# A change to a kernel

A Trainium2 kernel in Tile for eight cores. Each change is traced through the code before it is run; then its result is given, and at the end why.

## The inputs

From the reference program:

~~~python
D_MODEL = 1024
BATCH = 1
SEQ = 256
DEPTH = 2
EPS = 1e-6
POOL_WINDOWS = (2, 4, 8, 16)
N_POOL_GROUPS = len(POOL_WINDOWS)
POOL_GROUP_DIM = D_MODEL // N_POOL_GROUPS
HEAD_DIM = 64
HEADS_PER_GROUP = D_MODEL // HEAD_DIM
DILATED_PATTERNS = ((128, 1), (512, 4), (2048, 16))
N_ATT_GROUPS = len(DILATED_PATTERNS)
N_HEADS_TOTAL = N_ATT_GROUPS * HEADS_PER_GROUP
Q_WIDTH = N_HEADS_TOTAL * HEAD_DIM
KV_WIDTH = 2 * Q_WIDTH
MERGED_WIDTH = HEADS_PER_GROUP * HEAD_DIM
QBLK = 128
NEG_INF = -1e30
N_BUCKETS = 32
MAX_EXACT = N_BUCKETS // 2
MAX_DISTANCE = 2048
D_FF_DENSE = ((8 * D_MODEL // 3 + 255) // 256) * 256
N_EXPERTS = 8
TOP_K = 2
D_FF_EXPERT = 7 * D_MODEL // 2
MOE_BLOCK = 256
N_A_LAYERS = DEPTH // 2
N_B_LAYERS = DEPTH - N_A_LAYERS
N_DENSE = (DEPTH + 1) // 2
N_MOE = DEPTH // 2
kernel_name = "yoco_pool_dilated_moe_hybrid"
_drawn_inputs = setup_float32
def setup_float32(seed: int = 0) -> dict:
    key = jax.random.key(0)
    ks = jax.random.split(key, 20)
    def nrm(k, shape, fan_in):
        return jax.random.normal(k, shape, jnp.float32) * (fan_in ** -0.5)
    def gain(k, shape):
        return 1.0 + 0.05 * jax.random.normal(k, shape, jnp.float32)
    return {
        "x": jax.random.normal(ks[0], (BATCH, SEQ, D_MODEL), jnp.float32),
        "a_norm": gain(ks[1], (N_A_LAYERS, D_MODEL)),
        "a_proj": nrm(ks[2], (N_A_LAYERS, N_POOL_GROUPS, POOL_GROUP_DIM, POOL_GROUP_DIM), POOL_GROUP_DIM),
        "a_scale": gain(ks[3], (N_A_LAYERS, D_MODEL)),
        "kv_norm": gain(ks[4], (D_MODEL,)),
        "w_kv": nrm(ks[5], (D_MODEL, KV_WIDTH), D_MODEL),
        "b_norm": gain(ks[6], (N_B_LAYERS, D_MODEL)),
        "w_q": nrm(ks[7], (N_B_LAYERS, D_MODEL, Q_WIDTH), D_MODEL),
        "w_o": nrm(ks[8], (N_B_LAYERS, MERGED_WIDTH, D_MODEL), MERGED_WIDTH),
        "rel_bias": 0.5 * jax.random.normal(ks[9], (N_BUCKETS, N_HEADS_TOTAL), jnp.float32),
        "ffn_norm": gain(ks[10], (DEPTH, D_MODEL)),
        "dense_w_gate": nrm(ks[11], (N_DENSE, D_MODEL, D_FF_DENSE), D_MODEL),
        "dense_w_up": nrm(ks[12], (N_DENSE, D_MODEL, D_FF_DENSE), D_MODEL),
        "dense_w_down": nrm(ks[13], (N_DENSE, D_FF_DENSE, D_MODEL), D_FF_DENSE),
        "moe_router": nrm(ks[14], (N_MOE, D_MODEL, N_EXPERTS), D_MODEL),
        "moe_w_gate": nrm(ks[15], (N_MOE, N_EXPERTS, D_MODEL, D_FF_EXPERT), D_MODEL),
        "moe_w_up": nrm(ks[16], (N_MOE, N_EXPERTS, D_MODEL, D_FF_EXPERT), D_MODEL),
        "moe_w_down": nrm(ks[17], (N_MOE, N_EXPERTS, D_FF_EXPERT, D_MODEL), D_FF_EXPERT),
        "final_norm": gain(ks[18], (D_MODEL,)),
    }
def setup_float32(seed=0):
    import zlib
    import numpy as np
    out = dict(_drawn_inputs(seed))
    spreads = {}
    factors = {'b_norm': 3.869}
    for name, (base, spread) in spreads.items():
        noise = np.random.default_rng([zlib.crc32(name.encode()), seed]).standard_normal(out[name].shape)
        drawn = base * np.exp(spread * noise) if base else spread * noise
        out[name] = __import__('jax').numpy.asarray(drawn.astype(out[name].dtype))
    for name, factor in factors.items():
        out[name] = (out[name] * factor).astype(out[name].dtype)
    return out
def setup_inputs():
    return {k: jnp.asarray(v).astype(jnp.bfloat16) for k, v in setup_float32(0).items()}
~~~

## The kernel

This version passes the check below. Parts that the changes do not touch are left out, as marked.

~~~python
import math
import numpy as np
import concourse.bass as bass
import concourse.tile as tile
from concourse import mybir
F32 = mybir.dt.float32
BF16 = mybir.dt.bfloat16
F16 = mybir.dt.float16
ACT = mybir.ActivationFunctionType
ALU = mybir.AluOpType
AX = mybir.AxisListType
NCORES = 8
D = 1024
S = 256
EPS = 1e-6
WINDOWS = (2, 4, 8, 16)
NEG = -1e30
FD = 352
FTS = ((0, 128), (128, 128), (256, 96))
FE = 3584
NF = 28
GROUPS = [list(range(8))]
ALL8 = ("core_a", "core_b", "hbm")
def input_shard_spec():
    return {
        "w_o": (None, ALL8, None),
        "dense_w_gate": (None, None, ALL8),
        "dense_w_up": (None, None, ALL8),
        "dense_w_down": (None, ALL8, None),
        "moe_w_gate": (None, ALL8, None, None),
        "moe_w_up": (None, ALL8, None, None),
        "moe_w_down": (None, ALL8, None, None),
    }
def _bf16(a):
    import ml_dtypes
    return np.ascontiguousarray(a).astype(ml_dtypes.bfloat16)
def _bucket(n):
    nf = np.maximum(n, 1).astype(np.float32)
    large = 16 + (np.log(nf / np.float32(16)) / np.float32(math.log(2048 / 16)) * np.float32(16)).astype(np.int32)
    large = np.minimum(large, 31)
    return np.where(n < 16, n, large)
C_ID, C_J, C_UT, C_SEL = 0, 128, 256, 384
NCST = 448
BAND_W = 160
def _constants():
    sel = np.zeros((128, 64), np.float32)
    for t in range(2):
        for q in range(16):
            sel[q::16, 32 * t + t * 16 + q] = 1.0
    band = np.zeros((128, 4, BAND_W), np.float32)
    s = np.arange(256)
    for g, w in enumerate(WINDOWS):
        full = np.zeros((256, 256), np.float32)
        for j in s:
            lo = max(j + 1 - w, 0)
            full[lo:j + 1, j] = w / (j + 1 - lo)
            full[j, j] -= w
        band[:, g, 0:128] = full[0:128, 0:128]
        band[:, g, 128:144] = full[128:256, 128:144]
        band[:, g, 144:160] = full[0:128, 128:144]
    oh = np.zeros((33, 3, 384), np.float32)
    delta = 255 - np.arange(384)
    for g, (w, dil) in enumerate(((128, 1), (512, 4), (2048, 16))):
        ok = (delta >= 0) & (delta % dil == 0) & (delta // dil <= w // dil)
        b = _bucket(np.maximum(delta, 0))
        for u in range(384):
            oh[b[u] if ok[u] else 32, g, u] = 1.0
    return sel.astype(np.float16), band.astype(np.float16), _bf16(oh)
def kernel(tc, ins, outs):
    nc = tc.nc
    V, A, PE, G, SP = nc.vector, nc.scalar, nc.tensor, nc.gpsimd, nc.sync
    out = outs[0]
    pid = nc.partition_id()
    cst_np, band_np, oh_np = _constants()
    cst_d = nc.inline_tensor(cst_np, name="kcst")
    band_d = nc.inline_tensor(band_np, name="kband")
    oh_d = nc.inline_tensor(oh_np, name="koh")
    tev_d = nc.dram_tensor("tev_scratch", [2, 3, 384], BF16)
    CAP = 84
    EXTRA = (256 - CAP) // 2
    SYNC = mybir.DependencyInfo(mybir.DependencyClass.Sync, mybir.DependencyReason.DATA)
    import contextlib
    with contextlib.ExitStack() as es:
        wpool = es.enter_context(tc.sbuf_pool(name="wpool", bufs=1))
        pers = es.enter_context(tc.sbuf_pool(name="pers", bufs=1))
        psum = es.enter_context(tc.psum_pool(name="ps", bufs=6))
        psr = es.enter_context(tc.psum_pool(name="psr", bufs=1))
        def bank(dt=F32):
            if dt is F32:
                return psum.tile([128, 512], F32, tag="b", name="b")
            return psum.tile([128, 1024], F16, tag="b", name="bh")
        mg = [wpool.tile([128, 8, 512], BF16, name=f"mg{i}") for i in range(7)]
        mu = [wpool.tile([128, 8, 512], BF16, name=f"mu{i}") for i in range(6)]
        early = wpool.tile([128, 4096], BF16, name="early", tag="mu6")
        cst = pers.tile([128, NCST], F16, name="cst")
        ident = cst[:, C_ID:C_ID + 128]
        gbc = pers.tile([32, 1024], BF16, name="gbc", tag="gbc")
        nhalf = pers.tile([128, 8], F32, name="nhalf")
        gains = pers.tile([128, 4, 8], F32, name="gains")
        resid = [psr.tile([32, 512], F32, name=f"resid{h}") for h in range(2)]
        rt32 = pers.tile([128, 8, 8], F32, name="rt32")
        V.memset(nhalf[:], -0.5)
        invw = pers.tile([128, 8], F32, name="invw")
        for g in range(4):
            V.memset(invw[:, 2 * g:2 * g + 2], 1.0 / WINDOWS[g])
        zz = pers.tile([128, 512], BF16, name="zz")
        V.memset(zz[:], 0.0)
        ones = pers.tile([128, 128], F16, name="ones")
        V.memset(ones[:], 1.0)
        iota = pers.tile([128, 256], F16, name="iota")
        dist = pers.tile([128, 2, 128], F16, name="dist")
        G.iota(dist[:, 0, :], pattern=[[1, 128]], base=0, channel_multiplier=-1, allow_small_or_imprecise_dtypes=True)
        G.iota(dist[:, 1, :], pattern=[[1, 128]], base=-127, channel_multiplier=1, allow_small_or_imprecise_dtypes=True)
        V.tensor_scalar(cst[:, C_ID:C_ID + 128], dist[:, 0, :], 0.0, None, ALU.is_equal)
        V.tensor_scalar(cst[:, C_J:C_J + 128], dist[:, 1, :], 0.0, None, ALU.is_equal)
        cstl = V.tensor_scalar(cst[:, C_UT:C_UT + 128], dist[:, 0, :], 0.0, None, ALU.is_ge)
        heavy = []
        def weight_dma(out, in_, depth=4):
            ins_ = SP.dma_start(out=out, in_=in_)
            if len(heavy) >= depth:
                tc.add_manual_dep(ins_.ins, heavy[-depth].ins.name, SYNC, reason="bounded backlog")
            heavy.append(ins_)
        def rstd(ss, n, name, pool):
            ms = pool.tile([ss.shape[0], n], F32, name=name + "_ms")
            V.scalar_tensor_tensor(ms[:], ss[:, :, 0], EPS, ss[:, :, 1], ALU.add, ALU.add)
            r = pool.tile([ss.shape[0], n], F32, name=name + "_r")
            G.tensor_tensor(r[:], ms[:], nhalf[0:ss.shape[0], 0:n], ALU.pow)
            return r
        def exchange_partials(part, recv):
            with tc.collective(replica_groups=GROUPS, shared_outs=[recv[:]], sems=1) as cc:
                inc = cc.remote_dma_broadcast_einops(
                    recv[:], part[:], remote_sem=cc.sems[0], rearrange="R (S p) t f -> S (R p) t f")
                cc.wait_inc(cc.sems[0], inc, acquire=[recv[:]])
        def gather_rows(src, dst):
            with tc.collective(replica_groups=GROUPS, shared_outs=[dst[:]], sems=1) as cc:
                inc = cc.remote_dma_broadcast_einops(
                    dst[:], src[:], remote_sem=cc.sems[0], repeat="R (t p) f -> S (R p) t f",
                    sizes={"t": 2, "p": 16})
                cc.wait_inc(cc.sems[0], inc, acquire=[dst[:]])
        def add_received(recv):
            for hf in range(2):
                for t in range(2):
                    mm = PE.matmul(resid[hf][:], lhsT=cst[:, C_SEL + 32 * t:C_SEL + 32 * t + 32],
                                   rhs=recv[:, t, hf * 512:(hf + 1) * 512], start=False, stop=(t == 1),
                                   skip_group_check=True)
            return mm
        def square_sums(ss, pool):
            sq = pool.tile([32, 2, 512], BF16, name="rsq", tag="y")
            for hf in range(2):
                A.activation(sq[:, hf, :], resid[hf][:], ACT.Square, scale=1.0 / 32, accum_out=ss[:, 0, hf:hf + 1])
        def keep_warm(n, after=None):
            with (tc.issue_after(after.ins) if after is not None else contextlib.nullcontext()):
                wb = bank()
                for _ in range(n):
                    PE.matmul(wb[:], lhsT=zz[:, 0:128], rhs=zz[:], start=True, stop=True)
        def buf_e(name):
            return pers.tile([128, 2, 1024], F16, name=name, tag="E4")
        def buf_f(name, dt=F16):
            return pers.tile([128, 2, 1024], dt, name=name, tag="F4")
        with tc.sbuf_pool(name="front", bufs=1) as fr:
            wq = fr.tile([128, 8, 3, 128], BF16, name="wq")
            wk = fr.tile([128, 8, 3, 128], BF16, name="wk")
            wv = fr.tile([128, 8, 3, 128], BF16, name="wv")
            sa_cm = tc.sbuf_pool(name="sa", bufs=1)
            sa = sa_cm.__enter__()
            warm = sa.tile([128, 1], F32, name="warm")
            A.activation(warm[:], nhalf[:, 0:1], ACT.Sqrt, scale=-1.0)
            x = sa.tile([128, 2, 1024], BF16, name="x")
            for t in range(2):
                SP.dma_start(out=x[:, t, :], in_=ins["x"][0, t * 128:(t + 1) * 128, :])
            grow = sa.tile([32, 128], BF16, name="grow")
            gsrc = [ins["a_norm"][0], ins["ffn_norm"][0], ins["kv_norm"][:], ins["b_norm"][0]]
            for i, src in enumerate(gsrc):
                (A if i < 3 else G).dma_start(out=grow[8 * i:8 * i + 8, :], in_=src.rearrange("(t p) -> t p", p=128))
            band = sa.tile([128, 4, BAND_W], F16, name="band")
            A.dma_start(out=cst[:, C_SEL:C_SEL + 64], in_=cst_d[:, :])
            SP.dma_start(out=band[:], in_=band_d[:, :, :])
            proj = sa.tile([128, 8, 256], BF16, name="proj", tag="C4")
            SP.dma_start(out=proj[:], in_=ins["a_proj"][0].rearrange("g (c p) d -> p (g c) d", p=128))
            sbc = early[:, 2304:3328]
            srow = sa.tile([1, 1024], BF16, name="srow")
            G.dma_start(out=srow[:], in_=ins["a_scale"][0:1, :])
            frow = pers.tile([1, 1024], BF16, name="frow")
            G.dma_start(out=frow[:], in_=ins["ffn_norm"][1:2, :])
            oh = early[0:33, 0:1152].rearrange("p (a b) -> p a b", a=3)
            SP.dma_start(out=oh, in_=oh_d[:, :, :])
            relx = sa.tile([33, 3, 2], BF16, name="relx")
            V.memset(relx[32:33, :, :], NEG)
            dg = sa.tile([128, 8, FD], BF16, name="dg")
            du = sa.tile([128, 8, FD], BF16, name="du")
            for w, nm in ((dg, "dense_w_gate"), (du, "dense_w_up")):
                for q in range(2):
                    SP.dma_start(out=w[:, 4 * q:4 * q + 4, :], in_=ins[nm][0, q * 512:(q + 1) * 512, :].rearrange("(k p) f -> p k f", p=128))
            dd = sa.tile([128, 3, 1024], BF16, name="dd")
            SP.dma_start(out=dd[:, 0:2, :], in_=ins["dense_w_down"][0, 0:256, :].rearrange("(k p) f -> p k f", p=128))
            SP.dma_start(out=dd[0:96, 2, :], in_=ins["dense_w_down"][0, 256:352, :])
            tev = early[0:2, 1152:2304].rearrange("p (a b) -> p a b", a=3)
            for g in range(3):
                for q in range(2):
                    weight_dma(wq[:, 4 * q:4 * q + 4, g, :], ins["w_q"][0, q * 512:(q + 1) * 512, bass.ds(pid * 128 + g * 1024, 128)].rearrange("(k p) f -> p k f", p=128))
                for q in range(2):
                    weight_dma(wk[:, 4 * q:4 * q + 4, g, :], ins["w_kv"][q * 512:(q + 1) * 512, bass.ds(pid * 128 + g * 1024, 128)].rearrange("(k p) f -> p k f", p=128))
            for g in range(3):
                for q in range(2):
                    weight_dma(wv[:, 4 * q:4 * q + 4, g, :], ins["w_kv"][q * 512:(q + 1) * 512, bass.ds(pid * 128 + (g + 3) * 1024, 128)].rearrange("(k p) f -> p k f", p=128))
            wo = fr.tile([128, 1024], BF16, name="wo")
            weight_dma(wo[:], ins["w_o"][0])
            def load_gate_up(i, qs=range(4)):
                for q in qs:
                    for wt, nm in ((mg, "moe_w_gate"), (mu, "moe_w_up")):
                        weight_dma(wt[i][:, 2 * q:2 * q + 2, :],
                                   ins[nm][0, 0, q * 256:(q + 1) * 256, i * 512:(i + 1) * 512].rearrange("(k p) f -> p k f", p=128))
            keep_warm(11)
            ssx = sa.tile([128, 2, 2], F32, name="ssx")
            V.memset(ssx[:], 0.0)
            sqx = sa.tile([128, 2, 1024], F16, name="sqx", tag="A4")
            xn = fr.tile([128, 2, 1024], F16, name="xn", tag="D4")
            A.activation(sqx[:, 0, :], x[:, 0, :], ACT.Square, scale=1.0 / 32, accum_out=ssx[:, 0, 0:1])
            with tc.issue_after(cstl.ins):
                V.scalar_tensor_tensor(sqx[:, 1, 0:512], x[:, 1, 0:512], 1.0 / D, x[:, 1, 0:512], ALU.mult, ALU.mult,
                                       accum_out=ssx[:, 1, 0:1])
            A.activation(sqx[:, 1, 512:1024], x[:, 1, 512:1024], ACT.Square, scale=1.0 / 32, accum_out=ssx[:, 1, 1:2])
            mx = sa.tile([128, 2], F32, name="mx")
            V.scalar_tensor_tensor(mx[:], ssx[:, :, 0], EPS, ssx[:, :, 1], ALU.add, ALU.add)
            rs = sa.tile([128, 2], F32, name="rs")
            A.activation(rs[:], mx[:], ACT.Sqrt)
            rx = sa.tile([128, 2], F32, name="rx")
            V.reciprocal(rx[:], rs[:])
            G.iota(iota[:], pattern=[[1, 256]], base=1, channel_multiplier=0, allow_small_or_imprecise_dtypes=True)
            selx = fr.tile([128, 2, 32], F16, name="selx")
            G.memset(selx[:], 0.0)
            for g in range(3):
                G.dma_start(out=relx[0:32, g, :], in_=ins["rel_bias"][:, bass.ds(pid * 2 + g * 16, 2)])
            rtb = fr.tile([128, 8, 8], BF16, name="rtb")
            G.dma_start(out=rtb[:], in_=ins["moe_router"][0].rearrange("(p k) e -> p k e", k=8))
            grt = fr.tile([128, 8], BF16, name="grt")
            G.dma_start(out=grt[:], in_=ins["ffn_norm"][1].rearrange("(p k) -> p k", k=8))
            V.tensor_scalar(xn[:, 0, 0:512], x[:, 0, 0:512], rx[:, 0:1], None, ALU.mult)
            xa = A.activation(xn[:, 1, 0:512], x[:, 1, 0:512], ACT.Copy, scale=rx[:, 1:2])
            V.tensor_scalar(xn[:, 0, 512:1024], x[:, 0, 512:1024], rx[:, 0:1], None, ALU.mult)
            xl = V.tensor_scalar(xn[:, 1, 512:1024], x[:, 1, 512:1024], rx[:, 1:2], None, ALU.mult)
            gps = bank()
            PE.matmul(gps[:, 0:32], lhsT=grow[:], rhs=cst[0:32, C_ID:C_ID + 32], start=True, stop=True)
            sbps = [bank(), bank()]
            for hf in range(2):
                PE.matmul(sbps[hf][:], lhsT=ones[0:1, :], rhs=srow[:, hf * 512:(hf + 1) * 512], start=True, stop=True)
            gw = sa.tile([128, 8], F32, name="gw")
            with tc.issue_after(xl.ins):
                V.tensor_copy(gains[:].rearrange("p a b -> p (a b)"), gps[:, 0:32])
                V.tensor_tensor(gw[:], gains[:, 0, :], invw[:], ALU.mult)
                V.tensor_copy(sbc[:, 0:512], sbps[0][:])
            with tc.issue_after(xa.ins):
                A.copy(sbc[:, 512:1024], sbps[1][:])
            projs = fr.tile([128, 8, 256], F16, name="projs")
            gq = fr.tile([128, 8], F32, name="gq")
            with tc.issue_after(xl.ins):
                V.tensor_scalar(gq[:], gains[:, 3, :], 0.125, None, ALU.mult)
                for g in range(4):
                    V.tensor_tensor(projs[:, 2 * g:2 * g + 2, :], proj[:, 2 * g:2 * g + 2, :],
                                    sbc[:, g * 256:(g + 1) * 256].unsqueeze(1).to_broadcast([128, 2, 256]), ALU.mult)
            pooledT = fr.tile([128, 8, 256], F16, name="pooledT")
            for b in range(4):
# ... lines 263 to 274 left out
            hg = sa.tile([128, 8, 256], F16, name="hg", tag="C4")
            sqh = sa.tile([128, 8, 256], BF16, name="sqh", tag="A4")
# ... lines 277 to 290 left out
            hdn = sa.tile([128, 3, 256], F16, name="hdn")
            rh = sa.tile([128, 256], F32, name="rh")
            gu = {}
            def gate_up(i, parts=(0, 1)):
                f0, fw = FTS[i]
                gu.setdefault(i, {})
                for j in parts:
                    w = (dg, du)[j]
                    ps_ = gu[i][j] = bank()
                    for k in range(8):
                        PE.matmul(ps_[0:fw, 0:256], lhsT=w[:, k, f0:f0 + fw], rhs=hg[:, k, :],
                                  start=(k == 0), stop=(k == 7))
            def act_mul(i):
                f0, fw = FTS[i]
                gp_, up_ = gu[i][0], gu[i][1]
                gs = sa.tile([128, 256], F32, name=f"gs{i}", tag="gs", bufs=2)
                V.tensor_tensor(gs[0:fw, :], gp_[0:fw, 0:256], rh[0:fw, :], ALU.mult)
                A.activation(gs[0:fw, :], gs[0:fw, :], ACT.Silu)
                V.tensor_tensor(hdn[0:fw, i, :], up_[0:fw, 0:256], gs[0:fw, :], ALU.mult)
            warm1 = sa.tile([128, 1], F32, name="warm1")
# ... lines 311 to 316 left out
            mh = sa.tile([128, 2], F32, name="mh")
            V.tensor_scalar(mh[:], ssp[:, 0:2], 1.0 / D, EPS, ALU.mult, ALU.add)
            rcol = sa.tile([128, 2], F32, name="rcol")
            G.tensor_tensor(rcol[:], mh[:], nhalf[:, 0:2], ALU.pow)
            diag = sa.tile([128, 2, 128], F16, name="diag")
# ... lines 322 to 334 left out
            part = fr.tile([128, 2, 1024], F16, name="part", tag="D4")
            recv = buf_e("recv")
            dps = [[bank(), bank()], [bank(), bank()]]
            for i, (f0, fw) in enumerate(FTS):
                for t in range(2):
                    for hf in range(2):
# ... lines 341 to 350 left out
            pm = fr.tile([128, 8, 2, 16], F16, name="pm")
            pview = pooledT[:].rearrange("p c (t s) -> p c t s", t=2)
            V.tensor_copy(pm[:], pview[:, :, :, bass.ds(pid * 16, 16)])
            for t in range(2):
                V.tensor_copy(selx[:, t, 16 * t:16 * t + 16], cst[:, bass.ds(pid * 16, 16)])
            tps = []
            with tc.issue_after(dlast.ins):
                for hf in range(2):
                    for t in range(2):
                        PE.matmul(resid[hf][:], lhsT=selx[:, t, :], rhs=x[:, t, hf * 512:(hf + 1) * 512],
                                  start=(t == 0), stop=False, skip_group_check=True)
                    for g in (2 * hf, 2 * hf + 1):
                        for cc in range(2):
                            PE.matmul(resid[hf][:, (g % 2) * 256:(g % 2 + 1) * 256], lhsT=pm[:, 2 * g + cc, :, :].rearrange("p a b -> p (a b)"),
                                      rhs=projs[:, 2 * g + cc, :], start=False, stop=False, skip_group_check=True)
                for g in range(3):
                    tps.append(bank())
                    tlast = PE.matmul(tps[g][0:2, 0:384], lhsT=relx[:, g, :], rhs=oh[:, g, :], start=True, stop=True)
            keep_warm(3, tlast)
            wqs, wks, wvs = (w[:].bitcast(F16) for w in (wq, wk, wv))
            with tc.issue_after(vlast.ins):
                for k in range(8):
                    wkl = V.tensor_scalar(wks[:, k, :, :], wk[:, k, :, :], gains[:, 2, k:k + 1], None, ALU.mult)
            with tc.issue_after(wkl.ins):
                for g in range(3):
                    V.tensor_copy(tev[:, g, :], tps[g][0:2, 0:384])
            SP.dma_start(out=tev_d[:, :, :], in_=tev)
            load_gate_up(0, range(2))
            bfl = fr.tile([128, 2, 3, 256], BF16, name="bfl")
            for hh in range(2):
                src = tev_d[hh, :, :]
                SP.dma_start(out=bfl[:, hh, :, :], in_=bass.AP(src.tensor, hh * 1152, [[1, 128], [384, 3], [1, 256]]))
            mu.append(wpool.tile([128, 8, 512], BF16, name="mu6", tag="mu6"))
            load_gate_up(0, range(2, 4))
            for i in range(1, 7):
                load_gate_up(i)
            with tc.issue_after(alast.ins):
                for k in range(8):
                    A.activation(wqs[:, k, :, :], wq[:, k, :, :], ACT.Copy, scale=gq[:, k:k + 1])
# ... lines 390 to 393 left out
            h2 = sc.tile([32, 1024], F16, name="h2")
# ... lines 395 to 399 left out
            cc1_cm.__exit__(None, None, None)
            with tc.issue_after(h2c.ins):
                V.tensor_tensor(rt32[:], rtb[:], grt[:].unsqueeze(2).to_broadcast([128, 8, 8]), ALU.mult)
                for k in range(8):
                    V.tensor_scalar(wvs[:, k, :, :], wv[:, k, :, :], gains[:, 2, k:k + 1], None, ALU.mult)
            with tc.issue_after(added.ins):
                gps2 = [bank(), bank()]
                for hf in range(2):
# ... lines 408 to 411 left out
            hnT = sc.tile([128, 8, 256], F16, name="hnT")
            for b in range(2):
                tpp = bank(F16)
                for di in range(4):
                    d = 4 * b + di
                    for t in range(2):
                        PE.transpose(tpp[:, di * 256 + t * 128:di * 256 + (t + 1) * 128], hx[:, t, d * 128:(d + 1) * 128], ident)
                dst = hnT[:, 4 * b:4 * b + 4, :].rearrange("p a b -> p (a b)")
                V.tensor_copy(dst[:, 0:512], tpp[:, 0:512])
                V.tensor_copy(dst[:, 512:1024], tpp[:, 512:1024])
            ss2 = sc.tile([128, 2, 2], F32, name="ss2")
            V.memset(ss2[:], 0.0)
            sq2 = sc.tile([128, 2, 1024], BF16, name="sq2")
            for t in range(2):
                A.activation(sq2[:, t, :], hx[:, t, :], ACT.Square, scale=1.0 / 32, accum_out=ss2[:, t, 0:1])
            r2 = rstd(ss2, 2, "r2", sc)
            diag2 = sc.tile([128, 2, 128], F16, name="diag2")
            for t in range(2):
                V.tensor_scalar(diag2[:, t, :], ident, r2[:, t:t + 1], None, ALU.mult)
            qT = sc.tile([128, 3, 256], F16, name="qT")
            kT = sc.tile([128, 3, 256], F16, name="kT")
            vt = sc.tile([128, 2, 384], F16, name="vt")
            rh2 = sc.tile([128, 256], F32, name="rh2")
            def bias_mm(dst, t, hh, g0, g1):
                w = (t + 1) * 128
                PE.matmul(dst[:, 0:(g1 - g0) * w], lhsT=cst[:, C_J:C_J + 128], rhs=bfl[:, hh, g0:g1, 256 - w:256],
                          start=True, stop=False, skip_group_check=True)
            def qk_mm(dst, o, t, hh, g):
                hs = slice(64 * hh, 64 * hh + 64)
                w = (t + 1) * 128
                PE.matmul(dst[:, o:o + w], lhsT=qT[hs, g, t * 128:(t + 1) * 128], rhs=kT[hs, g, 0:w], start=False, stop=True,
                          skip_group_check=True)
            for g in range(3):
                qkp = []
                for w, dst in ((wqs, qT), (wks, kT)):
                    ps_ = bank()
                    for k in range(8):
                        PE.matmul(ps_[:, 0:256], lhsT=w[:, k, g, :], rhs=hnT[:, k, :], start=(k == 0), stop=(k == 7))
                    qkp.append((dst[:, g, :], ps_[:, 0:256]))
                    if g == 1 and w is wqs:
                        rbp2 = bank()
# ... lines 453 to 457 left out
                if g == 0:
                    qk0 = qkp
                else:
                    for qk in qkp:
                        V.tensor_tensor(qk[0], qk[1], rh2[:], ALU.mult)
            qklast = nc.cur_bb.bb.instructions[-1]
            lgA = [bank(), bank()]
            lgB = [bank(), bank()]
            for hh in range(2):
                bias_mm(lgA[hh], 1, hh, 0, 2)
                bias_mm(lgB[hh], 1, hh, 2, 3)
            for g in range(3):
                for hh in range(2):
                    qk_mm(lgB[hh] if g == 2 else lgA[hh], 0 if g == 2 else 256 * g, 1, hh, g)
            llast = nc.cur_bb.bb.instructions[-1]
            with tc.issue_after(llast):
                vps = []
                for t in range(2):
                    vp = bank()
                    for k in range(8):
                        PE.matmul(vp[:, 0:384], lhsT=hnT[:, k, t * 128:(t + 1) * 128],
                                  rhs=wvs[:, k, :, :].rearrange("p a b -> p (a b)"), start=(k == 0), stop=(k == 7))
                    vps.append(vp)
                lg0 = [bank(), bank()]
                for hh in range(2):
                    bias_mm(lg0[hh], 0, hh, 0, 3)
                    for g in range(3):
                        qk_mm(lg0[hh], g * 128, 0, hh, g)
            units = [(1, 0), (1, 1), (0, 0), (0, 1)]
            Ps = {}
            sums = {}
            def softmax_front(t, hh):
                tiles = [lgA[hh][:, 0:512], lgB[hh][:, 0:256]] if t == 1 else [lg0[hh][:, 0:384]]
                nm2 = sc.tile([128, 2], F32, name=f"nm{t}{hh}")
                for i, lg in enumerate(tiles):
                    last = V.tensor_reduce(nm2[:, i:i + 1], lg, AX.X, ALU.max, negate=True)
                nmx = nm2[:, 0:1]
                if t == 1:
                    nm1 = sc.tile([128, 1], F32, name=f"nmx{t}{hh}")
                    last = V.tensor_tensor(nm1[:], nm2[:, 0:1], nm2[:, 1:2], ALU.min)
                    nmx = nm1[:]
                P = sc.tile([128, 768], F16, name=f"P{t}{hh}")
                psm = sc.tile([128, 2], F32, name=f"psm{t}{hh}")
                o = 0
                for i, lg in enumerate(tiles):
                    A.activation(P[:, o:o + lg.shape[-1]], lg, ACT.Exp, bias=nmx, accum_out=psm[:, i:i + 1])
                    o += lg.shape[-1]
                Ps[t, hh] = P
                sums[t, hh] = psm
                return last
            def vchain(t, hh, prev):
                o = 768 if t == 1 else 384
                P, psm = Ps[t, hh], sums[t, hh]
                with (tc.issue_after(prev.ins) if prev is not None else contextlib.nullcontext()):
                    tot = psm[:, 0:1]
                    if t == 1:
                        pst = sc.tile([128, 1], F32, name=f"pst{t}{hh}")
                        V.tensor_tensor(pst[:], psm[:, 0:1], psm[:, 1:2], ALU.add)
                        tot = pst[:]
                    pri = sc.tile([128, 1], F32, name=f"pri{t}{hh}")
                    V.reciprocal(pri[:], tot)
                    return V.tensor_scalar(P[:, 0:o], P[:, 0:o], pri[:], None, ALU.mult)
# ... lines 520 to 534 left out
            oT = sc.tile([128, 256], F16, name="oT")
            ob = {}
            for t, hh in units:
                hs = slice(64 * hh, 64 * hh + 64)
                nk = t + 1
                P = Ps[t, hh]
# ... lines 541 to 543 left out
                PT = sc.tile([128, 768], F16, name=f"PT{t}{hh}", tag="PT", bufs=2)
# ... lines 545 to 554 left out
            part2 = fr.tile([128, 2, 1024], F16, name="part2", tag="D4")
# ... lines 556 to 562 left out
            ge = pers.tile([128, 2, 9], F32, name="ge")
# ... lines 564 to 570 left out
        with tc.sbuf_pool(name="back", bufs=1, reuse_waits="tile") as bk:
            WA, WB = 768, 256
            mdA = [bk.tile([128, 4, WA], BF16, name=f"mdA{i}") for i in range(7)]
            mdB = [bk.tile([128, 4, WB], BF16, name=f"mdB{i}") for i in range(7)]
# ... lines 575 to 583 left out
            h3 = bk.tile([32, 1024], F32, name="h3", tag="t4")
            h3g = bk.tile([32, 1024], F16, name="h3g", tag="h3g")
            identf = bk.tile([32, 32], F32, name="identf")
            V.tensor_copy(identf[:], cst[0:32, C_ID:C_ID + 32])
            ss3 = bk.tile([32, 1, 2], F32, name="ss3")
            sq3 = bk.tile([32, 2, 512], BF16, name="sq3", tag="y")
            def sq_act(hf):
                A.activation(sq3[:, hf, :], resid[hf][:], ACT.Square, scale=1.0 / 32, accum_out=ss3[:, 0, hf:hf + 1])
# ... lines 592 to 603 left out
            h3T = bk.tile([128, 8, 32], F32, name="h3T", tag="xsT")
# ... lines 605 to 608 left out
            gate = bk.tile([32, 9], F32, name="gate")
            top = bk.tile([32, 8], F32, name="top")
            V.max(top[:], lp[0:32, 0:8])
            nv1 = bk.tile([32, 1], F32, name="nv1")
            V.tensor_scalar(nv1[:], top[:, 0:1], r3[:], -1.0, ALU.mult, ALU.mult)
            ee = bk.tile([32, 8], F32, name="ee")
            A.activation(ee[:], lp[0:32, 0:8], ACT.Exp, bias=nv1[:], scale=r3[:])
            V.tensor_copy(gate[:, 8:9], r3[:])
            gm = bk.tile([32, 8], F32, name="gm")
            gsum = bk.tile([32, 1], F32, name="gsum")
            V.scalar_tensor_tensor(gm[:], lp[0:32, 0:8], top[:, 1:2], ee[:], ALU.is_ge, ALU.mult, accum_out=gsum[:])
            gri = bk.tile([32, 1], F32, name="gri")
            V.reciprocal(gri[:], gsum[:])
            V.tensor_scalar(gate[:, 0:8], gm[:], gri[:], None, ALU.mult)
            warm2 = bk.tile([32, 1], F32, name="warm2")
# ... lines 624 to 632 left out
            mk = bk.tile([128, 2], F16, name="mk")
            go = bk.tile([128, 2], F32, name="go")
# ... lines 635 to 638 left out
            key = bk.tile([128, 2], F32, name="key")
            V.tensor_tensor(key[:], cp[:, 0:2], mk[:], ALU.mult)
            keep_warm(4)
            fbc = pers.tile([32, 1024], BF16, name="fbc", tag="gbc")
            G.dma_start(out=frow[:], in_=ins["final_norm"][None, :])
            part3 = [bk.tile([128, 2, w], F16, name=f"part3{w}") for w in (WA, WB)]
            MX = max(CAP, EXTRA)
            gT = bk.tile([MX, 256], F16, name="gT")
            hm = bk.tile([128, NF, MX], F16, name="hm")
            y = bk.tile([MX, 1024], F16, name="y", tag="y")
            yT = bk.tile([128, 6, CAP], F16, name="yT", tag="t4")
            def select(P, lo, n, col):
                for t in range(2):
                    V.tensor_scalar(P[:, t, :], iota[:, lo:lo + n], key[:, t:t + 1], (ge[:, t, 8:9] if col else go[:, t:t + 1]), ALU.is_equal, ALU.mult)
            def gather_slots(Pm, xsT, n):
                for q in range(2):
                    xp = bank()
                    for di in range(4):
                        d = 4 * q + di
                        for t in range(2):
                            PE.matmul(xp[:, di * n:(di + 1) * n], lhsT=hx3[:, t, d * 128:(d + 1) * 128], rhs=Pm[:, t, :],
                                      start=(t == 0), stop=(t == 1))
                    (V.tensor_copy if q == 0 else A.copy)(xsT[:, 4 * q:4 * q + 4, :], xp[:, 0:4 * n].rearrange("p (a b) -> p a b", a=4))
            def gate_up(xsT, Pg, n, tag):
                for b in range(7):
# ... lines 664 to 670 left out
                    sg = bk.tile([128, 4 * MX], F16, tag="sg", name=f"sg{tag}{b}", bufs=2)
# ... lines 672 to 680 left out
            def extra_pass(lo, n, first):
                ex = pers.tile([128, 12, n], F16, name=f"ex{lo}", tag="E4")
# ... lines 683 to 701 left out
            Pm = bk.tile([128, 2, CAP], F16, name="Pm")
            Pg = bk.tile([128, 2, CAP], F16, name="Pg")
            xsT = bk.tile([128, 8, CAP], F16, name="xsT", tag="xsT")
# ... lines 705 to 713 left out
            warm3 = bk.tile([32, 1], F32, name="warm3")
            with tc.issue_after(silu.ins):
                A.activation(warm3[:], ones[0:32, 0:1], ACT.Sqrt)
            mka = bk.tile([128, 2, 8], F16, name="mka")
# ... lines 718 to 721 left out
            cmax = bk.tile([1, 1], F32, name="cmax")
            V.tensor_reduce(cmax[:], cnt[0:1, 0:8], AX.X, ALU.max)
            cnt_i = bk.tile([1, 1], mybir.dt.int32, name="cnt_i")
# ... lines 725 to 737 left out
            recv3_t = pers.tile([128, 2048], F16, name="recv3", tag="E4")
            def halves(r):
                return [v.rearrange("p (t f) -> p t f", t=2) for v in (r[:, 0:2 * WA], r[:, 2 * WA:2048])]
# ... lines 741 to 744 left out
            def send(hf):
                inc = cc.remote_dma_broadcast_einops(recv3[hf], part3[hf][:], remote_sem=cc.sems[hf],
                                                     rearrange="R (S p) t f -> S (R p) t f")
                cc.wait_inc(cc.sems[hf], inc, acquire=[recv3[hf]])
            def add3(hf):
                for c0, r, w, o in (((512, resid[1], 256, 0), (0, resid[0], 512, 0)) if hf == 0 else ((0, resid[1], 256, 256),)):
                    for t in range(2):
                        mm = PE.matmul(r[:, o:o + w], lhsT=cst[:, C_SEL + 32 * t:C_SEL + 32 * t + 32], rhs=recv3[hf][:, t, c0:c0 + w],
                                       start=False, stop=(t == 1), skip_group_check=True)
                return mm
            yp1 = bank()
            def down_b(f0, f1):
                for f in range(f0, f1):
                    mm = PE.matmul(yp1[0:n, 0:WB], lhsT=hm[:, f, 0:n], rhs=mdB[f // 4][:, f % 4, :], start=(f == 0), stop=(f == NF - 1),
                                   skip_group_check=True)
                return mm
            def scatter(dp, o, t, c0, w):
                return PE.matmul(dp[:, o:o + w], lhsT=gT[0:n, t * 128:(t + 1) * 128], rhs=y[0:n, c0:c0 + w], start=True, stop=True,
                                 skip_group_check=True)
# ... lines 764 to 790 left out
            ss4 = bk.tile([32, 4], F32, name="ss4")
            b4, s4, r4 = (bk.tile([32, 1], F32, name=nm) for nm in ("b4", "s4", "r4"))
            sq4 = bk.tile([32, 2, 512], BF16, name="sq4", tag="sq4")
            fo32 = bk.tile([32, 1024], F32, name="fo32", tag="t4")
            fo = bk.tile([32, 1024], BF16, name="fo", tag="h3g")
            def norm_half(hf):
                for i, r, o, c0, w in (((1, 1, 0, 512, 256), (0, 0, 0, 0, 512)) if hf == 0 else ((2, 1, 256, 768, 256),)):
                    with (tc.issue_after(al.ins) if i == 0 else contextlib.nullcontext()):
                        al = A.activation(sq4[:, r, o:o + w], resid[r][:, o:o + w], ACT.Square, scale=1.0 / 32, accum_out=ss4[:, i:i + 1])
                    if hf == 1:
                        A.activation(s4[:], ss4[:, 2:3], ACT.Sqrt, bias=b4[:])
                    with (tc.issue_after(vl.ins) if i == 0 else contextlib.nullcontext()):
                        vl = V.tensor_tensor(fo32[:, c0:c0 + w], resid[r][:, o:o + w], fbc[:, c0:c0 + w], ALU.mult)
                if hf == 0:
                    V.scalar_tensor_tensor(b4[:], ss4[:, 0:1], EPS, ss4[:, 1:2], ALU.add, ALU.add)
            def norm_end():
                V.reciprocal(r4[:], s4[:])
                V.tensor_scalar(fo[:, 0:640], fo32[:, 0:640], r4[:], None, ALU.mult)
                A.activation(fo[:, 640:1024], fo32[:, 640:1024], ACT.Copy, scale=r4[:])
            def share():
                with tc.collective(replica_groups=GROUPS, shared_outs=[fin], sems=2) as c:
                    incs = [c.remote_dma_broadcast_einops(fin[:, t, :], fo[16 * t:16 * t + 16, :], remote_sem=c.sems[t],
                                                          repeat="R p f -> S (R p) f") for t in range(2)]
                    for t in range(2):
                        c.wait_inc(c.sems[t], incs[t], acquire=[fin[:, t, :]])
# ... lines 816 to 826 left out
            with tc.If(nreg > CAP, preferred_fallthrough_block=False):
# ... lines 828 to 830 left out
                recv3_t = pers.tile([128, 2048], F16, name="recv3x", tag="E4")
# ... lines 832 to 843 left out
~~~

## The check

Each version is built for the chip and then run in the instruction-level simulator with its race detector on. The run must end, and the outputs must be finite and agree with the reference within bounds. A version can fail by a data race, a semaphore race, a deadlock, NaN or inf, wrong values, a read of memory that it has not written, or a refusal by the build. The simulator fills memory that was never written with NaN and refuses most reads of bytes that still belong to an earlier tile. Tile gives a tile its slot at its first write; tiles of one tag take their slots in the order in which the code first writes them, while other ready work may be reordered; a deadlock over slots is found when the kernel is built.

## Change 1, to the kernel above

~~~diff
--- before.py
+++ after.py
@@ -42,40 +42,26 @@
 C_ID, C_J, C_UT, C_SEL = 0, 128, 256, 384
 NCST = 448
 BAND_W = 160
+NOH = 129 + 64 + 16
+TEV = 384 + 128 + 32
 def _constants():
     sel = np.zeros((128, 64), np.float32)
     for t in range(2):
         for q in range(16):
             sel[q::16, 32 * t + t * 16 + q] = 1.0
-    band = np.zeros((128, 4, BAND_W), np.float32)
-    s = np.arange(256)
-    for g, w in enumerate(WINDOWS):
-        full = np.zeros((256, 256), np.float32)
-        for j in s:
-            lo = max(j + 1 - w, 0)
-            full[lo:j + 1, j] = w / (j + 1 - lo)
-            full[j, j] -= w
-        band[:, g, 0:128] = full[0:128, 0:128]
-        band[:, g, 128:144] = full[128:256, 128:144]
-        band[:, g, 144:160] = full[0:128, 128:144]
-    oh = np.zeros((33, 3, 384), np.float32)
-    delta = 255 - np.arange(384)
-    for g, (w, dil) in enumerate(((128, 1), (512, 4), (2048, 16))):
-        ok = (delta >= 0) & (delta % dil == 0) & (delta // dil <= w // dil)
-        b = _bucket(np.maximum(delta, 0))
-        for u in range(384):
-            oh[b[u] if ok[u] else 32, g, u] = 1.0
-    return sel.astype(np.float16), band.astype(np.float16), _bf16(oh)
+    deltas = np.concatenate([np.arange(128, -1, -1), np.arange(252, -1, -4), np.arange(240, -1, -16)])
+    oh = np.zeros((32, NOH), np.float32)
+    oh[_bucket(deltas), np.arange(NOH)] = 1.0
+    return sel.astype(np.float16), _bf16(oh)
 def kernel(tc, ins, outs):
     nc = tc.nc
     V, A, PE, G, SP = nc.vector, nc.scalar, nc.tensor, nc.gpsimd, nc.sync
     out = outs[0]
     pid = nc.partition_id()
-    cst_np, band_np, oh_np = _constants()
+    cst_np, oh_np = _constants()
     cst_d = nc.inline_tensor(cst_np, name="kcst")
-    band_d = nc.inline_tensor(band_np, name="kband")
     oh_d = nc.inline_tensor(oh_np, name="koh")
-    tev_d = nc.dram_tensor("tev_scratch", [2, 3, 384], BF16)
+    tev_d = nc.dram_tensor("tev_scratch", [2, TEV], BF16)
     CAP = 84
     EXTRA = (256 - CAP) // 2
     SYNC = mybir.DependencyInfo(mybir.DependencyClass.Sync, mybir.DependencyReason.DATA)
@@ -111,6 +97,9 @@
         dist = pers.tile([128, 2, 128], F16, name="dist")
         G.iota(dist[:, 0, :], pattern=[[1, 128]], base=0, channel_multiplier=-1, allow_small_or_imprecise_dtypes=True)
         G.iota(dist[:, 1, :], pattern=[[1, 128]], base=-127, channel_multiplier=1, allow_small_or_imprecise_dtypes=True)
+        n16 = pers.tile([128, 2, 16], F32, name="n16")
+        G.iota(n16[:, 0, :], pattern=[[1, 16]], base=1, channel_multiplier=0, allow_small_or_imprecise_dtypes=True)
+        G.iota(n16[:, 1, :], pattern=[[1, 16]], base=128, channel_multiplier=-1, allow_small_or_imprecise_dtypes=True)
         V.tensor_scalar(cst[:, C_ID:C_ID + 128], dist[:, 0, :], 0.0, None, ALU.is_equal)
         V.tensor_scalar(cst[:, C_J:C_J + 128], dist[:, 1, :], 0.0, None, ALU.is_equal)
         cstl = V.tensor_scalar(cst[:, C_UT:C_UT + 128], dist[:, 0, :], 0.0, None, ALU.is_ge)
@@ -174,7 +163,19 @@
                 (A if i < 3 else G).dma_start(out=grow[8 * i:8 * i + 8, :], in_=src.rearrange("(t p) -> t p", p=128))
             band = sa.tile([128, 4, BAND_W], F16, name="band")
             A.dma_start(out=cst[:, C_SEL:C_SEL + 64], in_=cst_d[:, :])
-            SP.dma_start(out=band[:], in_=band_d[:, :, :])
+            for g, w in enumerate(WINDOWS):
+                V.scalar_tensor_tensor(band[:, g, 0:128], dist[:, 0, :], float(w), cst[:, C_UT:C_UT + 128], ALU.is_lt, ALU.mult)
+            fac = sa.tile([128, 4, 16], F32, name="fac")
+            fix = sa.tile([128, 4, 16], F32, name="fix")
+            n16r = sa.tile([128, 16], F32, name="n16r")
+            V.reciprocal(n16r[:], n16[:, 0, :])
+            for g, w in enumerate(WINDOWS):
+                V.tensor_scalar(fac[:, g, :], n16r[:], float(w), 1.0, ALU.mult, ALU.max)
+            V.scalar_tensor_tensor(fix[:], fac[:], -1.0, band[:, :, 0:16], ALU.add, ALU.mult)
+            for g, w in enumerate(WINDOWS):
+                V.scalar_tensor_tensor(band[:, g, 0:128], ident, float(-w), band[:, g, 0:128], ALU.mult, ALU.add)
+            V.tensor_copy(band[:, :, 128:144], band[:, :, 0:16])
+            bandl = V.tensor_tensor(band[:, :, 0:16], band[:, :, 0:16], fix[:], ALU.add)
             proj = sa.tile([128, 8, 256], BF16, name="proj", tag="C4")
             SP.dma_start(out=proj[:], in_=ins["a_proj"][0].rearrange("g (c p) d -> p (g c) d", p=128))
             sbc = early[:, 2304:3328]
@@ -182,10 +183,9 @@
             G.dma_start(out=srow[:], in_=ins["a_scale"][0:1, :])
             frow = pers.tile([1, 1024], BF16, name="frow")
             G.dma_start(out=frow[:], in_=ins["ffn_norm"][1:2, :])
-            oh = early[0:33, 0:1152].rearrange("p (a b) -> p a b", a=3)
-            SP.dma_start(out=oh, in_=oh_d[:, :, :])
-            relx = sa.tile([33, 3, 2], BF16, name="relx")
-            V.memset(relx[32:33, :, :], NEG)
+            oh = early[0:32, 0:NOH]
+            SP.dma_start(out=oh, in_=oh_d[:, :])
+            relx = sa.tile([32, 3, 2], BF16, name="relx")
             dg = sa.tile([128, 8, FD], BF16, name="dg")
             du = sa.tile([128, 8, FD], BF16, name="du")
             for w, nm in ((dg, "dense_w_gate"), (du, "dense_w_up")):
@@ -194,7 +194,8 @@
             dd = sa.tile([128, 3, 1024], BF16, name="dd")
             SP.dma_start(out=dd[:, 0:2, :], in_=ins["dense_w_down"][0, 0:256, :].rearrange("(k p) f -> p k f", p=128))
             SP.dma_start(out=dd[0:96, 2, :], in_=ins["dense_w_down"][0, 256:352, :])
-            tev = early[0:2, 1152:2304].rearrange("p (a b) -> p a b", a=3)
+            tev = early[0:2, 1152:1152 + TEV]
+            G.memset(tev, NEG)
             for g in range(3):
                 for q in range(2):
                     weight_dma(wq[:, 4 * q:4 * q + 4, g, :], ins["w_q"][0, q * 512:(q + 1) * 512, bass.ds(pid * 128 + g * 1024, 128)].rearrange("(k p) f -> p k f", p=128))
@@ -216,7 +217,7 @@
             sqx = sa.tile([128, 2, 1024], F16, name="sqx", tag="A4")
             xn = fr.tile([128, 2, 1024], F16, name="xn", tag="D4")
             A.activation(sqx[:, 0, :], x[:, 0, :], ACT.Square, scale=1.0 / 32, accum_out=ssx[:, 0, 0:1])
-            with tc.issue_after(cstl.ins):
+            with tc.issue_after(bandl.ins):
                 V.scalar_tensor_tensor(sqx[:, 1, 0:512], x[:, 1, 0:512], 1.0 / D, x[:, 1, 0:512], ALU.mult, ALU.mult,
                                        accum_out=ssx[:, 1, 0:1])
             A.activation(sqx[:, 1, 512:1024], x[:, 1, 512:1024], ACT.Square, scale=1.0 / 32, accum_out=ssx[:, 1, 1:2])
@@ -229,12 +230,30 @@
             G.iota(iota[:], pattern=[[1, 256]], base=1, channel_multiplier=0, allow_small_or_imprecise_dtypes=True)
             selx = fr.tile([128, 2, 32], F16, name="selx")
             G.memset(selx[:], 0.0)
+            for g, w in enumerate(WINDOWS):
+                G.tensor_scalar(band[:, g, 144:160], n16[:, 1, :], float(w), None, ALU.is_lt)
             for g in range(3):
-                G.dma_start(out=relx[0:32, g, :], in_=ins["rel_bias"][:, bass.ds(pid * 2 + g * 16, 2)])
+                G.dma_start(out=relx[:, g, :], in_=ins["rel_bias"][:, bass.ds(pid * 2 + g * 16, 2)])
             rtb = fr.tile([128, 8, 8], BF16, name="rtb")
             G.dma_start(out=rtb[:], in_=ins["moe_router"][0].rearrange("(p k) e -> p k e", k=8))
             grt = fr.tile([128, 8], BF16, name="grt")
             G.dma_start(out=grt[:], in_=ins["ffn_norm"][1].rearrange("(p k) -> p k", k=8))
+            E1 = fr.tile([68, 256], F16, name="E1")
+            E2 = fr.tile([48, 256], F16, name="E2")
+            R1 = fr.tile([68, 2, 256], BF16, name="R1")
+            R2 = fr.tile([48, 2, 256], BF16, name="R2")
+            G.memset(E2[:], 0.0)
+            G.memset(R2[:], 0.0)
+            for E, R, nb, m0, wd in ((E1, R1, 64, 64, 4), (E2, R2, 16, 32, 16)):
+                q_ = sa.tile([m0 + wd, 2, 256], F16, name=f"q{wd}")
+                G.iota(q_[0:nb, 0, :].rearrange("p (a b) -> p a b", b=wd), pattern=[[1, nb], [0, wd]], base=1 - nb, channel_multiplier=1,
+                       allow_small_or_imprecise_dtypes=True)
+                G.iota(q_[:, 1, :].rearrange("p (a b) -> p a b", b=wd), pattern=[[0, nb], [1, wd]], base=m0, channel_multiplier=-1,
+                       allow_small_or_imprecise_dtypes=True)
+                G.tensor_scalar(E[0:nb, :], q_[0:nb, 0, :], 0.0, None, ALU.is_equal)
+                G.tensor_scalar(E[m0:m0 + wd, :], q_[m0:m0 + wd, 1, :], 0.0, None, ALU.is_equal)
+                for hh in range(2):
+                    G.tensor_scalar(R[m0:m0 + wd, hh, :], E[m0:m0 + wd, :], 1.0, -NEG, ALU.subtract, ALU.mult)
             V.tensor_scalar(xn[:, 0, 0:512], x[:, 0, 0:512], rx[:, 0:1], None, ALU.mult)
             xa = A.activation(xn[:, 1, 0:512], x[:, 1, 0:512], ACT.Copy, scale=rx[:, 1:2])
             V.tensor_scalar(xn[:, 0, 512:1024], x[:, 0, 512:1024], rx[:, 0:1], None, ALU.mult)
@@ -353,7 +372,7 @@
             V.tensor_copy(pm[:], pview[:, :, :, bass.ds(pid * 16, 16)])
             for t in range(2):
                 V.tensor_copy(selx[:, t, 16 * t:16 * t + 16], cst[:, bass.ds(pid * 16, 16)])
-            tps = []
+            OHS = (0, 129, 193, NOH)
             with tc.issue_after(dlast.ins):
                 for hf in range(2):
                     for t in range(2):
@@ -363,23 +382,25 @@
                         for cc in range(2):
                             PE.matmul(resid[hf][:, (g % 2) * 256:(g % 2 + 1) * 256], lhsT=pm[:, 2 * g + cc, :, :].rearrange("p a b -> p (a b)"),
                                       rhs=projs[:, 2 * g + cc, :], start=False, stop=False, skip_group_check=True)
+                tps = bank()
                 for g in range(3):
-                    tps.append(bank())
-                    tlast = PE.matmul(tps[g][0:2, 0:384], lhsT=relx[:, g, :], rhs=oh[:, g, :], start=True, stop=True)
+                    tlast = PE.matmul(tps[0:2, OHS[g]:OHS[g + 1]], lhsT=relx[:, g, :], rhs=oh[:, OHS[g]:OHS[g + 1]], start=True, stop=True)
             keep_warm(3, tlast)
             wqs, wks, wvs = (w[:].bitcast(F16) for w in (wq, wk, wv))
             with tc.issue_after(vlast.ins):
                 for k in range(8):
                     wkl = V.tensor_scalar(wks[:, k, :, :], wk[:, k, :, :], gains[:, 2, k:k + 1], None, ALU.mult)
             with tc.issue_after(wkl.ins):
-                for g in range(3):
-                    V.tensor_copy(tev[:, g, :], tps[g][0:2, 0:384])
-            SP.dma_start(out=tev_d[:, :, :], in_=tev)
+                for g, u in enumerate((127, 384, 512)):
+                    V.tensor_copy(tev[:, u:u + OHS[g + 1] - OHS[g]], tps[0:2, OHS[g]:OHS[g + 1]])
+            SP.dma_start(out=tev_d[:, :], in_=tev)
             load_gate_up(0, range(2))
-            bfl = fr.tile([128, 2, 3, 256], BF16, name="bfl")
-            for hh in range(2):
-                src = tev_d[hh, :, :]
-                SP.dma_start(out=bfl[:, hh, :, :], in_=bass.AP(src.tensor, hh * 1152, [[1, 128], [384, 3], [1, 256]]))
+            bfl = fr.tile([128, 2, 256], BF16, name="bfl")
+            T1 = fr.tile([64, 2, 64], BF16, name="T1")
+            T2 = fr.tile([16, 2, 16], BF16, name="T2")
+            src = tev_d[:, :]
+            for dst, o, n_, w in ((T1, 384, 64, 64), (T2, 512, 16, 16), (bfl, 0, 128, 256)):
+                SP.dma_start(out=dst[:], in_=bass.AP(src.tensor, o, [[1, n_], [TEV, 2], [1, w]]))
             mu.append(wpool.tile([128, 8, 512], BF16, name="mu6", tag="mu6"))
             load_gate_up(0, range(2, 4))
             for i in range(1, 7):
@@ -425,6 +446,9 @@
             for t in range(2):
                 A.activation(sq2[:, t, :], hx[:, t, :], ACT.Square, scale=1.0 / 32, accum_out=ss2[:, t, 0:1])
             r2 = rstd(ss2, 2, "r2", sc)
+            for T, R, nb, wd in ((T1, R1, 64, 4), (T2, R2, 16, 16)):
+                for hh in range(2):
+                    G.tensor_copy(R[0:nb, hh, :].rearrange("p (a b) -> p a b", b=wd), T[:, hh, :].unsqueeze(2).to_broadcast([nb, nb, wd]))
             diag2 = sc.tile([128, 2, 128], F16, name="diag2")
             for t in range(2):
                 V.tensor_scalar(diag2[:, t, :], ident, r2[:, t:t + 1], None, ALU.mult)
@@ -432,10 +456,11 @@
             kT = sc.tile([128, 3, 256], F16, name="kT")
             vt = sc.tile([128, 2, 384], F16, name="vt")
             rh2 = sc.tile([128, 256], F32, name="rh2")
-            def bias_mm(dst, t, hh, g0, g1):
+            def bias_mm(dst, o, t, hh, g):
                 w = (t + 1) * 128
-                PE.matmul(dst[:, 0:(g1 - g0) * w], lhsT=cst[:, C_J:C_J + 128], rhs=bfl[:, hh, g0:g1, 256 - w:256],
-                          start=True, stop=False, skip_group_check=True)
+                lhsT = cst[:, C_J:C_J + 128] if g == 0 else (E1, E2)[g - 1][:, t * 128:(t + 1) * 128]
+                rhs = bfl[:, hh, 256 - w:256] if g == 0 else (R1, R2)[g - 1][:, hh, 0:w]
+                PE.matmul(dst[:, o:o + w], lhsT=lhsT, rhs=rhs, start=True, stop=False, skip_group_check=True)
             def qk_mm(dst, o, t, hh, g):
                 hs = slice(64 * hh, 64 * hh + 64)
                 w = (t + 1) * 128
@@ -464,8 +489,8 @@
             lgA = [bank(), bank()]
             lgB = [bank(), bank()]
             for hh in range(2):
-                bias_mm(lgA[hh], 1, hh, 0, 2)
-                bias_mm(lgB[hh], 1, hh, 2, 3)
+                for g in range(3):
+                    bias_mm(lgB[hh] if g == 2 else lgA[hh], 0 if g == 2 else 256 * g, 1, hh, g)
             for g in range(3):
                 for hh in range(2):
                     qk_mm(lgB[hh] if g == 2 else lgA[hh], 0 if g == 2 else 256 * g, 1, hh, g)
@@ -480,8 +505,8 @@
                     vps.append(vp)
                 lg0 = [bank(), bank()]
                 for hh in range(2):
-                    bias_mm(lg0[hh], 0, hh, 0, 3)
                     for g in range(3):
+                        bias_mm(lg0[hh], g * 128, 0, hh, g)
                         qk_mm(lg0[hh], g * 128, 0, hh, g)
             units = [(1, 0), (1, 1), (0, 0), (0, 1)]
             Ps = {}
~~~

### Trace

1. The diff in order.
   - Constants: `band` and the [33,3,384] `oh` tables go; `oh` becomes [32, 209], `TEV` = 544, `tev_d` becomes [2, 544].
   - `n16`: a [128,2,16] F32 tile with two iotas on G.
   - `band` is built on V from `dist` and `cst`, with `fac`, `fix`, `n16r`. G fills columns 144:160.
   - `oh` and `tev` are new views of `early`; `relx` has 32 rows; G memsets `tev`.
   - `sqx` on V is now issued after `bandl`.
   - `E1`, `E2`, `R1`, `R2` and the `q_` tiles are built on G.
   - `tps` becomes one bank with three matmuls.
   - `tev` copies go to offsets 127, 384, 512; `bfl` shrinks to [128,2,256]; `T1`, `T2` are new.
   - G copies `T` into `R`.
   - `bias_mm` takes one group per call; the `lgA`, `lgB`, `lg0` loops change to match.

2. Does the computed `band` equal the table? `dist[p,j]` = j−p. `is_lt w` times `C_UT` (j−p ≥ 0) gives 1 inside the window. `fix` is (max(w/(j+1),1)−1) times that, for columns 0:16, then −w goes on the diagonal. For w=16, j=0: 1−16+15 = 0, and the table has 16/1−16 = 0. For w=4, j=2, p=1: 1+(4/3−1) = 4/3, as before. Columns 128:144 copy 0:16 before `fix` is added, matching full counts at j ≥ 128. Columns 144:160 use 128+c−p < w; c=0, p=127 gives 1, a hit for every w, as the table has. All bytes of the 160 columns are written. The values agree.

3. Can `issue_after(bandl.ins)` close a cycle? `bandl` needs `dist`, `n16`, `cst` and `band`, all from early iotas and earlier V work. None needs `ssx` or `x`, so no cycle exists here.

4. `tev` and the tables. `deltas` holds 129 values 128..0, then 64 values 252..0 step 4, then 16 values 240..0 step 16: 209 = `NOH`. The copies put 129 at 127:256, 64 at 384:448, 16 at 512:528; the rest stays NEG from `G.memset(tev, NEG)`, which precedes in program order over the same `early` bytes, so Tile orders it. The view ends at 1696, below `sbc` at 2304. For group 0, index u means delta 255−u; u=127 is 128 and u=255 is 0, with NEG outside, as the old mask had.

5. DRAM bounds of the reads. `bfl`: 0+127+544+255 = 926. `T1`: 384+63+544+63 = 1054. `T2`: 512+15+544+15 = 1086. The tensor has 1088 elements, so all stay inside. Each destination is fully written: [128,2,256], [64,2,64], [16,2,16].

6. Three `start=True` matmuls in the one `tps` bank: do they damage each other? Columns are 0:129, 129:193, 193:209. The Trainium skill's PSUM page says a first matmul clears the written bits of the whole 2 KiB bank, not the data. Nothing accumulates onto these columns afterwards, and V reads data, so they survive.

7. `E`/`R` contents. `E1` [68,256]: rows 0:64 and 64:68 are both written. Row b is 1 where b = 63 − q//4; rows 64+r are 1 where q%4 = r. `R1` rows 64:68 are (E−1)·1e30: 0 on matching residue, −1e30 elsewhere, finite in BF16. `R1` rows 0:64 come later from `T1` by `G.tensor_copy`. Index 63−qb+kb yields delta 4(qb−kb); kb > qb lands in NEG. `E2` has 48 rows, 0:16 and 32:48, gap 16:32 zeroed by the memsets in both `E2` and `R2`. Products with zero weights are 0·(−1e30), finite. Last query block qb=63, kb=0: index 0, delta 252. The factorisation is right.

8. Legality on G. Sources and targets are SBUF, starting at partitions 0, 32, 64; no PSUM. Does a G instruction read partitions another core wrote? `E[m0:m0+wd]` is written and then read on the same partitions, and Tile tracks the pairs, those of `q_` and of `R2`'s memset and later writes too. The F16 stationary operand with BF16 moving operand is the pairing of `C_J` with `bfl`. Contraction sizes match: 128/128, 68/68, 48/48.

9. Space: `bfl` falls from 3072 to 1024 bytes a partition; `E`, `R`, `T` add 3392, `q_` at most 2048. Growth is small and the pools are partly unseen.

10. Now `bias_mm` on `lgA`. Every call has `start=True, stop=False`. Before, one call `bias_mm(lgA[hh], 1, hh, 0, 2)` wrote columns 0:512 with one start. Now for hh=0:
    - g=0: columns 0:256 of `lgA[0]`, start. Bits of the bank cleared, then set on 0:256.
    - g=1: columns 256:512 of the same bank, start. Bits of the whole bank cleared, then set only on 256:512.
    - g=2: `lgB[0]` 0:256, its own bank.

    The same happens for hh=1. A [128,512] F32 tile is 2048 bytes, exactly one bank, and all four quadrants are written each time.

11. Question: does the following `qk_mm` still add to the group 0 bias? `qk_mm` has `start=False`. After step 10 the bits of columns 0:256 are clear while the bias data remains. The skill's PSUM page says such a matmul overwrites where the bit is clear, and warns that two accumulation groups open in one bank × quadrant cannot both use the clearing flag; no error is raised. So `qk_mm(lgA[0], 0, 1, 0, 0)` overwrites the bias. `qk_mm(lgA[0], 256, 1, 0, 1)` finds its bits set and adds properly.

12. Could a different PE order rescue it? With the group 0 bias first, it would need the group 0 `qk_mm` ahead of the group 1 `bias_mm`. The code writes all bias calls first, and their operands (`E1`, `R1`, from `T1`) come well ahead of the projections' rescaled `qT`, `kT`. `skip_group_check=True` removes an objection. Nothing printed makes the order reverse.

13. `lg0`: per g the order is bias start, qk add, then next g. When g=1 clears the bits, columns 0:128 are already complete. g=2 is the same. Those logits are right.

14. Effect: for query rows 128..255, both heads, group 0 columns 0:256 carry bare q·k with no relative bias and no mask. Query 128 then sees keys 129..255, and delta above 128 is also admitted. Values stay finite: exp with the row max subtracted. A third of the keys of half of the rows is wrong in the softmax, with `b_norm` scaled by 3.869 making logits large, so the attention output moves well beyond rounding.

15. Weighing: bands, tables, DRAM reads, `E`/`R` and G work close. The lost bias in `lgA` comes with the order written and yields no NaN, no race and no refusal. The forecast is finite but wrong output.

Verdict before the run: it gives wrong values (chance of passing: 4 in 100).

### Result

The version failed with a data race.

~~~text
concourse.bass_interp.WorkerRaceCondition: Worker process crashed during simulation: 1 (exit code 1), 2 (exit code 1), 3 (exit code 1), 4 (exit code 1), 5 (exit code 1), 6 (exit code 1), 7 (exit code 1), 8 (exit code 1)
Worker 1 raised bass_rust.PsumBankConflict: PSUM bank conflict (core 0): PE WRITE(b_783) and the earlier PE WRITE(b_783) both use PSUM bank 4, partitions 0-31, and nothing orders them: the earlier instruction is PE instruction #518 and engine PE is only synchronized with PE instructions through #506. PSUM collision: two Tensor Engine matmuls from different row tiles (stationary operands at SBUF partitions 0 and 64, tiling mode 64x128) write the same PSUM bank quadrant (partitions 0-127 and 0-127) without ordering. The PE array runs different row tiles of one tiling mode concurrently; on trn2 t [cut]
Prior Instruction I-789 :  PE Matmult wait:S[DVE_88]>=92 out=[dt.float32@b_783_set:[[512, 128], [1, 256]]] in=[dt.bfloat16@R2_274_set+256:[[512, 48], [1, 256]], dt.float16@E2_272_set+128:[[256, 48], [1, 128]]] start_tensor_calc=True stop_tensor_calc=False tile_size=(64, 128) tile_position=(0, 0) ldweights=False  layer=timed_kernel
Current Instruction I-795 :  PE Matmult out=[dt.float32@b_783_set:[[512, 128], [1, 256]]] in=[dt.float16@kT_714_set+49664:[[768, 64], [1, 256]], dt.float16@qT_713_set+49792:[[768, 64], [1, 128]]] start_tensor_calc=False stop_tensor_calc=True tile_size=(64, 128) tile_position=(64, 0) ldweights=False  update:S[PE_88]++1 layer=timed_kernel
Prior Instruction Traceback:
File "kernel.py", line 493, in kernel
bias_mm(lgB[hh] if g == 2 else lgA[hh], 0 if g == 2 else 256 * g, 1, hh, g)
File "kernel.py", line 463, in bias_mm
PE.matmul(dst[:, o:o + w], lhsT=lhsT, rhs=rhs, start=True, stop=False, skip_group_check=True)
~~~

## Trying a fix

The earlier write, I-789, is the change's `E2`/`R2` bias matmul: its 48 rows give `tile_size=(64, 128)` at row 0. The current write, I-795, is `qk_mm` with `hh` = 1: `kT`/`qT` partitions 64-127, row tile 64 of the same mode. Both write `b_783`, that is `lgB[1]`, and queue order alone does not separate two row tiles. The old bias contracted 128 rows. The repair must lift `E2`/`R2` above 64 rows; moving the residue rows from 32 to 64 gives 80, with the gap zeroed, and serves `lg0` too. `E1` has 68 already. Steps 10 and 11 found a second slip, hidden here: only the first bias of a bank may start, so `start=(o == 0)`; later ones overwrite cleared bits.

~~~diff
--- before.py
+++ after.py
@@ -240,10 +240,10 @@
             G.dma_start(out=grt[:], in_=ins["ffn_norm"][1].rearrange("(p k) -> p k", k=8))
             E1 = fr.tile([68, 256], F16, name="E1")
-            E2 = fr.tile([48, 256], F16, name="E2")
+            E2 = fr.tile([80, 256], F16, name="E2")
             R1 = fr.tile([68, 2, 256], BF16, name="R1")
-            R2 = fr.tile([48, 2, 256], BF16, name="R2")
+            R2 = fr.tile([80, 2, 256], BF16, name="R2")
             G.memset(E2[:], 0.0)
             G.memset(R2[:], 0.0)
-            for E, R, nb, m0, wd in ((E1, R1, 64, 64, 4), (E2, R2, 16, 32, 16)):
+            for E, R, nb, m0, wd in ((E1, R1, 64, 64, 4), (E2, R2, 16, 64, 16)):
                 q_ = sa.tile([m0 + wd, 2, 256], F16, name=f"q{wd}")
                 G.iota(q_[0:nb, 0, :].rearrange("p (a b) -> p a b", b=wd), pattern=[[1, nb], [0, wd]], base=1 - nb, channel_multiplier=1,
@@ -461,5 +461,5 @@
                 lhsT = cst[:, C_J:C_J + 128] if g == 0 else (E1, E2)[g - 1][:, t * 128:(t + 1) * 128]
                 rhs = bfl[:, hh, 256 - w:256] if g == 0 else (R1, R2)[g - 1][:, hh, 0:w]
-                PE.matmul(dst[:, o:o + w], lhsT=lhsT, rhs=rhs, start=True, stop=False, skip_group_check=True)
+                PE.matmul(dst[:, o:o + w], lhsT=lhsT, rhs=rhs, start=(o == 0), stop=False, skip_group_check=True)
             def qk_mm(dst, o, t, hh, g):
                 hs = slice(64 * hh, 64 * hh + 64)
~~~

With 80 rows the group 2 bias should take the full 128-row mode, as group 0 and the 68-row group 1 do, so no second row tile of one mode remains. Free bytes per partition do not grow. The new start flag needs the group 0 bias first in its bank, as written; a reordering would lose the group 1 bias. The mode change back in `lg0` and the left-out lines remain the risks, and they look moderate. Chance of passing: 80 in 100.

The patched version passed the check.

The pass confirms the two mends together; neither was tested alone, and the patched version was not run on a chip. It cures the fault and gives up no part of the change. "only the first bias of a bank may start" is too strict: in `lg0` each earlier group was complete, so a start there lost nothing. "The repair must lift `E2`/`R2` above 64 rows" is also too strict: the rule is equally met where the two writes are ordered. Writing each `lgA` bias directly before its `qk_mm` is another mend for the start flag fault, not run here.

## Why change 1 failed

The Trainium skill's PSUM page gives the deciding rule: different row tiles may not access one bank at the same time, and software must order them. Before the change the bias used all 128 rows of `cst[:, C_J:C_J + 128]`, so no matmul from the other 64-row tile wrote a bank that `qk_mm` wrote.

For the second fault, the same page's rule is that a starting matmul clears the bank's written bits and a later matmul without start overwrites where they are clear. One bias call used to cover both groups of `lgA`.

A chip would be harmed where the two row tiles overlap: the page measures error 1004 from 4 columns up (not run here).

The trace in hindsight. Step 8 stopped short at "Contraction sizes match: 128/128, 68/68, 48/48.", which is true. It checked that the operands agree but not which rows of the array each matmul takes. The printed `[48, 256]`, `slice(64 * hh, 64 * hh + 64)` and the shared `lgB[hh]` show it.

Step 13's "Those logits are right" holds for the written bits but is unsafe for the version: in `lg0[1]` the 48-row bias for g=2 stands directly between qk matmuls at partitions 64 to 127 in the same bank, likely the same conflict (no run shows it). Step 15's "no race" holds for the lost bias alone; as a forecast for the version it is false.

Steps 10 and 11 name a real second fault by the PSUM page. The failing run stopped before values were compared, so no run shows it alone. The patched version does not have it.

To carry over. When a change shortens a matmul's contraction to 64 rows or fewer, or moves the partition where its operands start, list every other matmul of the same tiling mode into the same PSUM bank and quadrant with its operands' start partition, and require the row tiles to be the same or the writes ordered.
